# A change to a kernel

A Trainium2 kernel in Tile for eight cores. Each change is traced through the code before it is run; then its result is given, and at the end why.

## The reference

~~~python
import math
import jax, jax.numpy as jnp
from jax import lax
import numpy as np
D_MODEL = 1024
BATCH = 1
SEQ = 1024
DEPTH = 1
HEAD_DIM = 64
N_ATTN_HEADS = 8
ATTN_WIDTH = N_ATTN_HEADS * HEAD_DIM
LRU_WIDTH = D_MODEL - ATTN_WIDTH
N_LRU_BLOCKS = 8
LRU_BLOCK = LRU_WIDTH // N_LRU_BLOCKS
MIX_WIDTH = ATTN_WIDTH + LRU_WIDTH
IN_WIDTH = 3 * ATTN_WIDTH + 2 * LRU_WIDTH
CONV_WIDTH = 4
LRU_C = 8.0
D_FF = 4 * D_MODEL
BLOCK_Q = 128
EPS = 1e-6
kernel_name = 'hymba_style_rglru_stickbreaking_block'
def rms_norm(x, g):
    xf = x.astype(jnp.float32)
    y = xf * lax.rsqrt(jnp.mean(xf * xf, axis=-1, keepdims=True) + EPS)
    return (y * g.astype(jnp.float32)).astype(x.dtype)
def causal_depthwise_conv(u, w, b):
    S = u.shape[1]
    up = jnp.pad(u, ((0, 0), (CONV_WIDTH - 1, 0), (0, 0)))
    out = b
    for k in range(CONV_WIDTH):
        out = out + up[:, k:k + S] * w[k]
    return out
def _linear_rec_combine(left, right):
    a1, b1 = left
    a2, b2 = right
    return a1 * a2, a2 * b1 + b2
def rg_lru(u, w_rg, b_rg, w_ig, b_ig, lam):
    B, S, _ = u.shape
    ub = u.reshape(B, S, N_LRU_BLOCKS, LRU_BLOCK)
    r = jax.nn.sigmoid(jnp.einsum('bsnc,ncd->bsnd', ub, w_rg) + b_rg.reshape(N_LRU_BLOCKS, LRU_BLOCK))
    i = jax.nn.sigmoid(jnp.einsum('bsnc,ncd->bsnd', ub, w_ig) + b_ig.reshape(N_LRU_BLOCKS, LRU_BLOCK))
    r = r.reshape(B, S, LRU_WIDTH).astype(jnp.float32)
    i = i.reshape(B, S, LRU_WIDTH).astype(jnp.float32)
    log_a = -LRU_C * r * jax.nn.softplus(-lam.astype(jnp.float32))
    a = jnp.exp(log_a)
    mult = jnp.sqrt(-jnp.expm1(2.0 * log_a))
    bterm = mult * (i * u.astype(jnp.float32))
    _, h = lax.associative_scan(_linear_rec_combine, (a, bterm), axis=1)
    return h.astype(u.dtype)
def stick_breaking_attention(q, k, v):
    S = q.shape[1]
    scale = 1.0 / math.sqrt(HEAD_DIM)
    qf = q.astype(jnp.float32)
    kf = k.astype(jnp.float32)
    vf = v.astype(jnp.float32)
    outs = []
    for blk in range(S // BLOCK_Q):
        q0 = blk * BLOCK_Q
        end = q0 + BLOCK_Q
        z = jnp.einsum('bqhd,bkhd->bhqk', qf[:, q0:end], kf[:, :end]) * scale
        qpos = q0 + jnp.arange(BLOCK_Q)[:, None]
        kpos = jnp.arange(end)[None, :]
        mask = kpos < qpos
        log_one_minus = jnp.where(mask, jax.nn.log_sigmoid(-z), 0.0)
        suffix = lax.cumsum(log_one_minus, axis=3, reverse=True) - log_one_minus
        log_w = jax.nn.log_sigmoid(z) + suffix
        w = jnp.where(mask, jnp.exp(log_w), 0.0)
        outs.append(jnp.einsum('bhqk,bkhd->bqhd', w, vf[:, :end]))
    return jnp.concatenate(outs, axis=1).astype(v.dtype)
def hybrid_mixer(h, w_in, conv_w, conv_b, w_rg, b_rg, w_ig, b_ig, lam, q_norm_g, k_norm_g, w_out):
    B, S, _ = h.shape
    proj = h @ w_in
    q, k, v, xl, gl = jnp.split(proj, [ATTN_WIDTH, 2 * ATTN_WIDTH, 3 * ATTN_WIDTH, 3 * ATTN_WIDTH + LRU_WIDTH], axis=-1)
    q = rms_norm(q.reshape(B, S, N_ATTN_HEADS, HEAD_DIM), q_norm_g)
    k = rms_norm(k.reshape(B, S, N_ATTN_HEADS, HEAD_DIM), k_norm_g)
    v = v.reshape(B, S, N_ATTN_HEADS, HEAD_DIM)
    attn = stick_breaking_attention(q, k, v).reshape(B, S, ATTN_WIDTH)
    xl = causal_depthwise_conv(xl, conv_w, conv_b)
    lru = rg_lru(xl, w_rg, b_rg, w_ig, b_ig, lam) * jax.nn.gelu(gl)
    return jnp.concatenate([attn, lru], axis=-1) @ w_out
def sq_relu_mlp(h, w_up, w_down):
    return jnp.square(jax.nn.relu(h @ w_up)) @ w_down
def setup_float32(seed: int = 0) -> dict:
    key = jax.random.key(0)
    ks = jax.random.split(key, 17)
    f32 = jnp.float32
    nrm = lambda kk, shape, s: jax.random.normal(kk, shape, f32) * s
    a0 = jax.random.uniform(ks[10], (DEPTH, LRU_WIDTH), f32, minval=0.9, maxval=0.999)
    return {
        'x': jax.random.normal(ks[0], (BATCH, SEQ, D_MODEL), f32),
        'norm1_g': 1.0 + nrm(ks[1], (DEPTH, D_MODEL), 0.02),
        'w_in': nrm(ks[2], (DEPTH, D_MODEL, IN_WIDTH), D_MODEL ** -0.5),
        'conv_w': nrm(ks[3], (DEPTH, CONV_WIDTH, LRU_WIDTH), CONV_WIDTH ** -0.5),
        'conv_b': nrm(ks[4], (DEPTH, LRU_WIDTH), 0.01),
        'w_rg': nrm(ks[5], (DEPTH, N_LRU_BLOCKS, LRU_BLOCK, LRU_BLOCK), LRU_BLOCK ** -0.5),
        'b_rg': nrm(ks[6], (DEPTH, LRU_WIDTH), 0.01),
        'w_ig': nrm(ks[7], (DEPTH, N_LRU_BLOCKS, LRU_BLOCK, LRU_BLOCK), LRU_BLOCK ** -0.5),
        'b_ig': nrm(ks[8], (DEPTH, LRU_WIDTH), 0.01),
        'lru_lambda': jnp.log(a0) - jnp.log1p(-a0),
        'q_norm_g': 1.0 + nrm(ks[11], (DEPTH, HEAD_DIM), 0.02),
        'k_norm_g': 1.0 + nrm(ks[12], (DEPTH, HEAD_DIM), 0.02),
        'w_out': nrm(ks[13], (DEPTH, MIX_WIDTH, D_MODEL), MIX_WIDTH ** -0.5),
        'norm2_g': 1.0 + nrm(ks[14], (DEPTH, D_MODEL), 0.02),
        'w_up': nrm(ks[15], (DEPTH, D_MODEL, D_FF), D_MODEL ** -0.5),
        'w_down': nrm(ks[16], (DEPTH, D_FF, D_MODEL), D_FF ** -0.5),
    }
def reference_float32(x, norm1_g, w_in, conv_w, conv_b, w_rg, b_rg, w_ig, b_ig, lru_lambda, q_norm_g, k_norm_g, w_out, norm2_g, w_up, w_down):
    for l in range(DEPTH):
        h = rms_norm(x, norm1_g[l])
        x = x + hybrid_mixer(h, w_in[l], conv_w[l], conv_b[l], w_rg[l], b_rg[l], w_ig[l], b_ig[l],
                             lru_lambda[l], q_norm_g[l], k_norm_g[l], w_out[l])
        h = rms_norm(x, norm2_g[l])
        x = x + sq_relu_mlp(h, w_up[l], w_down[l])
    return x
_drawn_inputs = setup_float32
def setup_float32(seed=0):
    import zlib
    import numpy as np
    out = dict(_drawn_inputs(seed))
    spreads = {}
    factors = {'norm1_g': 4.154,
     'conv_b': 5.414,
     'b_rg': 33.672,
     'b_ig': 31.594,
     'q_norm_g': 8.0,
     'k_norm_g': 8.0,
     'norm2_g': 9.248}
    for name, (base, spread) in spreads.items():
        noise = np.random.default_rng([zlib.crc32(name.encode()), seed]).standard_normal(out[name].shape)
        drawn = base * np.exp(spread * noise) if base else spread * noise
        out[name] = __import__('jax').numpy.asarray(drawn.astype(out[name].dtype))
    for name, factor in factors.items():
        out[name] = (out[name] * factor).astype(out[name].dtype)
    return out
def setup_inputs():
    return {k: jnp.asarray(v).astype(jnp.bfloat16) for k, v in setup_float32(0).items()}
def reference(**inputs):
    out = reference_float32(**{k: v.astype(jnp.float32) for k, v in inputs.items()})
    return jax.tree.map(lambda v: v.astype(jnp.bfloat16), out)
~~~

## The kernel

This version passes the check below.

~~~python
from contextlib import ExitStack
import concourse.bass as bass
import concourse.tile as tile
from concourse import replica_groups as rg
from concourse import mybir
F32 = mybir.dt.float32
BF16 = mybir.dt.bfloat16
ALU = mybir.AluOpType
ACT = mybir.ActivationFunctionType
AX = mybir.AxisListType
_N_CORES = 8
EPS = 1e-6
ALL = ("core_a", "core_b", "hbm")
def input_shard_spec():
    return {
        "conv_w": (None, None, ALL),
        "conv_b": (None, ALL),
        "b_rg": (None, ALL),
        "b_ig": (None, ALL),
        "lru_lambda": (None, ALL),
        "w_rg": (None, ALL, None, None),
        "w_ig": (None, ALL, None, None),
        "w_out": (None, None, "hbm"),
        "w_up": (None, None, "hbm"),
        "w_down": (None, "hbm", None),
    }
def rev(ap):
    a = [list(d) for d in ap.ap]
    step, num = a[-1]
    a[-1] = [-step, num]
    return bass.AP(tensor=ap.tensor, offset=ap.offset + step * (num - 1), ap=a)
def kernel(tc, ins, outs):
    nc = tc.nc
    out = outs[0][0]
    x = ins["x"][0]
    w_in = ins["w_in"][0]
    w_out = ins["w_out"][0]
    w_up = ins["w_up"][0]
    w_down = ins["w_down"][0]
    V, S, G, T, Y = nc.vector, nc.scalar, nc.gpsimd, nc.tensor, nc.sync
    with ExitStack() as es:
        cst = es.enter_context(tc.sbuf_pool(name="cst", bufs=1))
        l1 = es.enter_context(tc.sbuf_pool(name="l1", bufs=1))
        wk = es.enter_context(tc.sbuf_pool(name="wk", bufs=2))
        sm = es.enter_context(tc.sbuf_pool(name="sm", bufs=2))
        ps = es.enter_context(tc.psum_pool(name="ps", bufs=2))
        pid_y = Y.partition_id()
        es.enter_context(tc.manual_schedule())
        S.preload_act_table_set("sigmoid_and_others")
        hT = [cst.tile([128, 8, 8, 64], BF16, name=f"hT{c}") for c in range(2)]
        mixr = [cst.tile([128, 8, 128], BF16, name=f"mixr{c}") for c in range(2)]
        wz = l1.tile([128, 512], BF16, tag="fin", name="wz")
        V.memset(wz[:], 0.0)
        ident = cst.tile([128, 128], BF16, name="ident")
        mask = cst.tile([128, 128], BF16, name="mask")
        G.memset(ident[:], 1.0)
        G.memset(mask[:], 0.0)
        G.affine_select(out=ident[:], in_=ident[:], pattern=[[-1, 128]], compare_op=ALU.is_equal, fill=0.0, base=0, channel_multiplier=1)
        G.affine_select(out=mask[:], in_=mask[:], pattern=[[-1, 128]], compare_op=ALU.is_gt, fill=-1e30, base=0, channel_multiplier=1)
        mhalf = cst.tile([128, 4], F32, name="mhalf")
        V.memset(mhalf[:], -0.5)
        lnb = cst.tile([128, 1], F32, name="lnb")
        V.memset(lnb[:], 1e-18)
        Ib = []
        for b in range(2):
            t = cst.tile([128, 1025], F32, name=f"I{b}")
            V.memset(t[:, 1024:1025], 1.0)
            Ib.append(t)
        X = [cst.tile([128, 259], BF16, name=f"X{c}") for c in range(2)]
        V.memset(X[0][64:128, 0:3], 0.0)
        wrg = cst.tile([128, 128], BF16, name="wrg")
        wig = cst.tile([128, 128], BF16, name="wig")
        V.memset(wrg[:], 0.0)
        V.memset(wig[:], 0.0)
        xown = l1.tile([128, 1024], BF16, tag="x2b", name="xown")
        for c in range(2):
            Y.dma_start(out=xown[c * 64:(c + 1) * 64, :], in_=x[bass.ds(pid_y * 64 + c * 512, 64), :])
        prow1 = cst.tile([8, 128], BF16, name="prow1")
        Y.dma_start(out=prow1[:], in_=ins["norm1_g"][0].rearrange("(r c) -> r c", c=128))
        win = cst.tile([128, 8, 5, 64], BF16, name="win")
        w_in_v = w_in.rearrange("(k p) c -> p k c", p=128)
        for j in (3, 4, 0, 1, 2):
            Y.dma_start(out=win[:, :, j, :], in_=w_in_v[:, :, bass.ds(pid_y * 64 + j * 512, 64)])
        def dup(ap):
            r = ap.shape[0]
            return ap.unsqueeze(1).to_broadcast([r, 2, 64])
        prow = cst.tile([18, 128], BF16, name="prow")
        def prd(a, b):
            return prow[a:b, :].rearrange("r (h c) -> r h c", h=2)
        for r, nm in ((12, "conv_b"), (13, "b_rg"), (14, "b_ig"), (15, "lru_lambda"), (16, "q_norm_g"), (17, "k_norm_g")):
            G.dma_start(out=prd(r, r + 1), in_=dup(ins[nm][:, :]))
        Y.dma_start(out=prd(8, 12), in_=dup(ins["conv_w"][0]))
        own = (pid_y % 2) * 512
        half = [own, 512 - own]
        for e in range(2):
            Y.dma_start(out=prow[4 * e:4 * e + 4, :], in_=ins["norm2_g"][0, bass.ds(half[e], 512)].rearrange("(r c) -> r c", c=128))
        for t, nm in ((wrg, "w_rg"), (wig, "w_ig")):
            for h in range(2):
                Y.dma_start(out=t[h * 64:(h + 1) * 64, h * 64:(h + 1) * 64], in_=ins[nm][0, 0])
        res = [hT[c][:].rearrange("p r k t -> p r (k t)") for c in range(2)]
        x2s = [cst.tile([128, 512], BF16, name=f"x2s{c}") for c in range(2)]
        dns = [cst.tile([128, 512], BF16, name=f"dns{c}") for c in range(2)]
        shared = [t[:] for t in hT + mixr + x2s + dns]
        cc = es.enter_context(tc.collective(replica_groups=[list(range(8))], shared_outs=shared, sems=12))
        sems = list(cc.sems)
        def warm(n, nm):
            t = ps.tile([128, 512], F32, tag="z", name=nm)
            for _ in range(n):
                T.matmul(t[:], lhsT=wz[:, 0:128], rhs=wz[:], start=True, stop=True)
        warm(8, "warm0")
        ss = cst.tile([128, 4], F32, name="ss")
        jk = [sm.tile([128, 512], BF16, tag="sq", name=f"jk{b}") for b in range(2)]
        S.activation(jk[0][:], xown[:, 0:512], ACT.Square, accum_out=ss[:, 0:1])
        V.scalar_tensor_tensor(out=jk[1][:], in0=xown[:, 512:1024], scalar=1.0, in1=xown[:, 512:1024], op0=ALU.mult, op1=ALU.mult, accum_out=ss[:, 1:2])
        V.tensor_tensor(out=ss[:, 2:3], in0=ss[:, 0:1], in1=ss[:, 1:2], op=ALU.add)
        V.tensor_scalar(out=ss[:, 2:3], in0=ss[:, 2:3], scalar1=1.0 / 1024, scalar2=EPS, op0=ALU.mult, op1=ALU.add)
        G.tensor_tensor(out=ss[:, 3:4], in0=ss[:, 2:3], in1=mhalf[:, 0:1], op=ALU.pow)
        dg = cst.tile([128, 128], BF16, name="dg")
        V.tensor_scalar(out=dg[:], in0=ident[:], scalar1=ss[:, 3:4], scalar2=None, op0=ALU.mult)
        hown = l1.tile([128, 2, 8, 64], BF16, tag="h2", name="hown")
        hps = [ps.tile([128, 4, 2, 64], F32, tag="mm", bufs=3, name=f"hps{b}") for b in range(2)]
        for k in range(8):
            T.matmul(hps[k // 4][:, k % 4].rearrange("p c t -> p (c t)"), lhsT=xown[:, k * 128:(k + 1) * 128], rhs=dg[:], start=True, stop=True)
        pp1_ps = ps.tile([128, 8], BF16, tag="ms", bufs=1, name="pp1_ps")
        T.transpose(pp1_ps[:], prow1[:], ident[0:8, 0:8])
        warm(4, "warm1")
        pp_ps = ps.tile([128, 18], BF16, tag="ms", bufs=1, name="pp_ps")
        T.transpose(pp_ps[:], prow[:], ident[0:18, 0:18])
        warm(8, "warm2")
        for c in range(2):
            V.tensor_copy(out=hown[:, c, 0:4, :], in_=hps[0][:, :, c, :])
            S.copy(hown[:, c, 4:8, :], hps[1][:, :, c, :])
            inc = cc.remote_dma_broadcast_einops(hT[c][:].rearrange("p r k t -> p r (k t)"), hown[:, c].rearrange("p k t -> p (k t)"), remote_sem=sems[c], repeat="R p f -> S p R f")
            cc.wait_inc(sems[c], inc, acquire=[hT[c][:]])
        scr3 = cst.tile([1, 4], F32, name="scr3")
        scr2 = cst.tile([1, 4], F32, name="scr2")
        scr = cst.tile([1, 8], BF16, name="scr")
        xo = [cst.tile([128, 512], BF16, name=f"xo{c}") for c in range(2)]
        wo = cst.tile([128, 8, 512], BF16, name="wo")
        wu = cst.tile([128, 8, 2048], BF16, name="wu")
        wd = cst.tile([128, 16, 1024], BF16, name="wd")
        def load_wu(n):
            for e in range(2):
                Y.dma_start(out=wu[:, 4 * e:4 * e + 4, n * 512:(n + 1) * 512], in_=w_up[bass.ds(half[e], 512), n * 512:(n + 1) * 512].rearrange("(k p) f -> p k f", p=128))
        def load_wd(e, q):
            Y.dma_start(out=wd[:, 8 * q:8 * q + 8, e * 512:(e + 1) * 512], in_=w_down[q * 1024:(q + 1) * 1024, bass.ds(half[e], 512)].rearrange("(m p) d -> p m d", p=128))
        def late_weights():
            Y.dma_start(out=scr2[:], in_=live["st", 1, 0][0:1, 0, :])
            load_wu(3)
        def last_weights():
            Y.dma_start(out=scr3[:], in_=live["x2", 0][0:1, 0:4])
            for e in (1, 0):
                for q in range(2):
                    load_wd(e, q)
        pp1 = cst.tile([128, 8], F32, name="pp1")
        V.tensor_copy(out=pp1[:], in_=pp1_ps[:])
        for k in range(8):
            V.tensor_scalar(out=win[:, k], in0=win[:, k], scalar1=pp1[:, k:k + 1], scalar2=None, op0=ALU.mult)
        pp = cst.tile([128, 18], F32, name="pp")
        V.tensor_copy(out=pp[:], in_=pp_ps[:])
        gqk = cst.tile([128, 1], F32, name="gqk")
        bh = cst.tile([128, 2], F32, name="bh")
        dcv = cst.tile([128, 4, 128], BF16, name="dcv")
        sp2 = cst.tile([128, 1], F32, name="sp2")
        nsp4 = cst.tile([128, 1], F32, name="nsp4")
        def params():
            V.tensor_tensor(out=gqk[:], in0=pp[:, 16:17], in1=pp[:, 17:18], op=ALU.mult)
            V.tensor_scalar(out=bh[:], in0=pp[:, 13:15], scalar1=0.5, scalar2=None, op0=ALU.mult)
            for k in range(4):
                V.tensor_scalar(out=dcv[:, k, :], in0=ident[:], scalar1=pp[:, 8 + k:9 + k], scalar2=None, op0=ALU.mult)
            S.activation(sp2[:], pp[:, 15:16], ACT.Softplus, scale=-1.0)
            S.preload_act_table_set("sigmoid_and_others")
            V.tensor_scalar(out=sp2[:], in0=sp2[:], scalar1=2.0, scalar2=None, op0=ALU.mult)
            V.tensor_scalar(out=nsp4[:], in0=sp2[:], scalar1=-2.0, scalar2=None, op0=ALU.mult)
        vt = cst.tile([128, 8, 64], BF16, name="vt")
        qT = cst.tile([64, 1024], BF16, name="qT")
        kT = cst.tile([64, 1024], BF16, name="kT")
        mix = [cst.tile([128, 4, 2, 128], BF16, name=f"mix{c}") for c in range(2)]
        gls = [cst.tile([128, 256], BF16, name=f"gl{c}") for c in range(2)]
        carry = cst.tile([128, 4], F32, name="carry")
        live = {}
        def hr(c, *hs):
            for h in hs:
                t = wk.tile([128, 8, 4, 64], BF16, tag="hr", name=f"hr{c}{h}")
                V.tensor_copy(out=t[:], in_=hT[c][:, 4 * h:4 * h + 4].rearrange("p r k t -> p k r t"))
                live["hr", c, h] = t
        def xg_mm(c, k0=0, k1=8):
            if k0 == 0:
                live["xg", c] = ps.tile([128, 512], F32, tag="mm", bufs=3, name=f"xg{c}")
            xg = live["xg", c]
            for k in range(k0, k1):
                T.matmul(xg[:], lhsT=win[:, k, 3:5, :].rearrange("p j c -> p (j c)"), rhs=hT[c][:, :, k, :], start=(k == 0), stop=(k == 7))
        def xg_ev(c):
            Xc, xg = X[c], live["xg", c]
            V.tensor_copy(out=Xc[0:64, 0:259], in_=xg[0:64, 253:512])
            if c == 0:
                V.tensor_copy(out=X[1][64:128, 0:3], in_=xg[0:64, 509:512])
        def xg_ev2(c):
            Xc, xg = X[c], live["xg", c]
            S.copy(Xc[64:128, 3:259], xg[0:64, 0:256])
            S.copy(gls[c][0:64, :], xg[64:128, 256:512])
            S.copy(gls[c][64:128, :], xg[64:128, 0:256])
        def qkv_mm(c, h, *tiles):
            i = 4 * c + 2 * h
            t = live["hr", c, h]
            if ("pj", c, h) not in live:
                live["pj", c, h] = ps.tile([128, 2, 256], F32, tag="mm", bufs=3, name=f"pj{i}")
            pj = live["pj", c, h]
            for a in tiles or range(2):
                for k in range(8):
                    T.matmul(pj[:, a, 0:192], lhsT=t[:, k, 2 * a:2 * a + 2, :].rearrange("p r t -> p (r t)"), rhs=win[:, k, 0:3, :].rearrange("p j c -> p (j c)"), start=(k == 0), stop=(k == 7))
        def qkv_sq(c, h):
            i = 4 * c + 2 * h
            pj = live["pj", c, h]
            sq = sm.tile([128, 2, 128], F32, tag="sq", name=f"sq{i}")
            S.activation(sq[:], pj[:, :, 0:128], ACT.Square)
            live["sq", c, h] = sq
        def qkv_v(c, h):
            i = 4 * c + 2 * h
            S.copy(vt[:, i:i + 2, :], live["pj", c, h][:, :, 128:192])
        def qkv_st(c, h):
            i = 4 * c + 2 * h
            st = sm.tile([128, 2, 4], F32, tag="st", name=f"st{i}")
            V.tensor_reduce(out=st[:, 0, :], in_=live["sq", c, h][:].rearrange("p a (j b) -> p (a j) b", j=2), axis=AX.X, op=ALU.add)
            V.tensor_scalar(out=st[:, 0, :], in0=st[:, 0, :], scalar1=64.0 * EPS, scalar2=None, op0=ALU.add)
            live["st", c, h] = st
        def qkv_pow(c, h):
            st = live["st", c, h]
            G.tensor_tensor(out=st[:, 1, :], in0=st[:, 0, :], in1=mhalf[:], op=ALU.pow)
        def qk_n(c, h):
            i = 4 * c + 2 * h
            pj, st = live["pj", c, h], live["st", c, h]
            qk = sm.tile([128, 2, 2, 64], BF16, tag="qk", name=f"qk{i}")
            V.tensor_tensor(out=qk[:], in0=pj[:, :, 0:128].rearrange("p a (j b) -> p a j b", j=2), in1=st[:, 1, :].rearrange("p (a j) -> p a j", a=2).unsqueeze(3).to_broadcast([128, 2, 2, 64]), op=ALU.mult)
            live["qk", c, h] = qk
        def qk_t(c, h):
            i = 4 * c + 2 * h
            qk = live["qk", c, h]
            qkT = ps.tile([128, 2, 128], BF16, tag="ms", bufs=1, name=f"qkT{i}")
            live["qkT", c, h] = qkT
            for a in range(2):
                T.transpose(qkT[:, a, :], qk[:, a].rearrange("p j b -> p (j b)"), ident[:])
            V.tensor_scalar(out=qT[:, i * 128:(i + 2) * 128], in0=qkT[0:64].rearrange("p a t -> p (a t)"), scalar1=gqk[0:64, :], scalar2=None, op0=ALU.mult)
        def k_ev(c, h):
            i = 4 * c + 2 * h
            qkT = live["qkT", c, h]
            S.copy(kT[:, i * 128:(i + 2) * 128], qkT[64:128].rearrange("p a t -> p (a t)"))
        def Z(i):
            n = (i + 1) * 128
            s = wk.tile([128, 1024], F32, tag="s", name=f"s{i}")
            for k0 in range(0, n, 512):
                m = min(512, n - k0)
                z = ps.tile([128, 512], F32, tag="z", name=f"z{i}_{k0}")
                last = k0 + m == n
                T.matmul(z[:, 0:m], lhsT=qT[:, i * 128:(i + 1) * 128], rhs=kT[:, k0:k0 + m], start=True, stop=not last)
                if last:
                    T.matmul(z[:, m - 128:m], lhsT=ident[:], rhs=mask[:], start=False, stop=True)
                live["z", i, k0] = z
            live["s", i] = s
        def SG(i):
            n = (i + 1) * 128
            for k0 in range(0, n, 512):
                m = min(512, n - k0)
                S.activation(live["s", i][:, k0:k0 + m], live["z", i, k0][:, 0:m], ACT.Sigmoid, scale=-8.0)
        def SC(i):
            n = (i + 1) * 128
            o = 1024 - n
            I = Ib[i % 2]
            sr = rev(live["s", i][:, 0:n])
            V.tensor_tensor_scan(out=rev(I[:, o:1024]), data0=sr, data1=sr, initial=1.0, op0=ALU.mult, op1=ALU.min)
            w = wk.tile([128, 1024], BF16, tag="w", name=f"w{i}")
            G.tensor_tensor(out=w[:, 0:n], in0=I[:, o + 1:1025], in1=I[:, o:1024], op=ALU.subtract)
            live["w", i] = w
        def W(i):
            w = live["w", i]
            tp = ps.tile([128, 8, 128], BF16, tag="tp", name=f"wtp{i}")
            for k in range(i + 1):
                T.transpose(tp[:, k, :], w[:, k * 128:(k + 1) * 128], ident[:])
            live["wtp", i] = tp
        def WE(i, eng=None):
            tp = live["wtp", i]
            wT = wk.tile([128, 8, 128], BF16, tag="wT", name=f"wT{i}")
            if eng is V:
                V.tensor_copy(out=wT[:, 0:i + 1], in_=tp[:, 0:i + 1])
            else:
                S.copy(wT[:, 0:i + 1], tp[:, 0:i + 1])
            live["wT", i] = wT
        def PV(i):
            c, wT = i // 4, live["wT", i]
            po = ps.tile([64, 128], F32, tag="ms", bufs=1, name=f"po{i}")
            for k in range(i + 1):
                T.matmul(po[:], lhsT=vt[:, k, :], rhs=wT[:, k, :], start=(k == 0), stop=(k == i))
            live["po", i] = po
        def MX(i):
            c, po = i // 4, live["po", i]
            S.copy(mix[c][0:64, i % 4, :, :], po[:].unsqueeze(1).to_broadcast([64, 2, 128]))
        def lt(nm, c, dt=F32):
            t = l1.tile([128, 256], dt, tag=nm, name=f"{nm}{c}")
            live[nm, c] = t
            return t
        def lru_u(c):
            gl, Xc = gls[c][:], X[c]
            u_ps = ps.tile([128, 256], F32, tag="z", name=f"u_ps{c}")
            for k in range(4):
                T.matmul(u_ps[:], lhsT=dcv[:, k, :], rhs=Xc[:, k:k + 256], start=(k == 0), stop=(k == 3))
            u = lt("u", c, BF16)
            S.activation(u[:], u_ps[:], ACT.Identity, bias=pp[:, 12:13])
        def lru_g2(c):
            gl = gls[c][:]
            g2 = lt("g2", c)
            S.activation(g2[:], gl, ACT.Square, scale=0.044715 ** 0.5)
            V.scalar_tensor_tensor(out=g2[:], in0=g2[:], scalar=1.0, in1=gl, op0=ALU.add, op1=ALU.mult)
        def lru_g(c):
            u = live["u", c]
            ri = ps.tile([128, 2, 256], F32, tag="z", name=f"ri{c}")
            T.matmul(ri[:, 0, :], lhsT=wrg[:], rhs=u[:], start=True, stop=True)
            T.matmul(ri[:, 1, :], lhsT=wig[:], rhs=u[:], start=True, stop=True)
            live["ri", c] = ri
        def lru_r(c):
            ri = live["ri", c]
            S.activation(lt("tr", c)[:], ri[:, 0, :], ACT.Tanh, bias=bh[:, 0:1], scale=0.5)
            S.activation(lt("ti", c)[:], ri[:, 1, :], ACT.Tanh, bias=bh[:, 1:2], scale=0.5)
        def lru_t(c):
            S.activation(lt("th", c)[:], live["tr", c][:], ACT.Tanh, bias=sp2[:], scale=sp2[:])
        def lru_tg(c):
            tg = lt("tg", c)
            S.activation(tg[:], live["g2", c][:], ACT.Tanh, scale=(2.0 / 3.141592653589793) ** 0.5)
        def lru_v(c):
            b = lt("b", c)
            V.scalar_tensor_tensor(out=b[:], in0=live["ti", c][:], scalar=1.0, in1=live["u", c][:], op0=ALU.add, op1=ALU.mult)
        def lru_vg(c):
            tg = live["tg", c]
            V.scalar_tensor_tensor(out=tg[:], in0=tg[:], scalar=1.0, in1=gls[c][:], op0=ALU.add, op1=ALU.mult)
        def lru_e(c):
            th, l1t, l2t, a, sq = live["th", c], lt("l1t", c), lt("l2t", c), lt("a", c), lt("sqt", c)
            S.preload_act_table_set("natural_log_exp_and_others")
            S.activation(l1t[:], th[:], ACT.Ln, bias=lnb[:])
            S.activation(l2t[:], th[:], ACT.Ln, bias=1.0)
            S.activation(a[:], live["tr", c][:], ACT.Exp, scale=nsp4[:], bias=nsp4[:])
        def lru_e2(c):
            l1t, l2t = live["l1t", c], live["l2t", c]
            V.scalar_tensor_tensor(out=l1t[:], in0=l1t[:], scalar=0.5, in1=l2t[:], op0=ALU.mult, op1=ALU.subtract)
        def lru_f(c):
            S.activation(live["sqt", c][:], live["l1t", c][:], ACT.Exp)
        def tanh_set():
            S.preload_act_table_set("sigmoid_and_others")
        def lru_h(c):
            a, b, sq, tg = live["a", c], live["b", c], live["sqt", c], live["tg", c]
            V.scalar_tensor_tensor(out=b[:], in0=b[:], scalar=0.5, in1=sq[:], op0=ALU.mult, op1=ALU.mult)
            h = lt("h", c)
            init = 0.0 if c == 0 else carry[64:128, 1:2]
            V.tensor_tensor_scan(out=h[64:128, :], data0=a[64:128, :], data1=b[64:128, :], initial=init, op0=ALU.mult, op1=ALU.add)
            V.tensor_copy(out=carry[0:64, 0:1], in_=h[64:128, 255:256])
            for q in range(2):
                sl = slice(64 * (1 - q), 64 * (1 - q) + 64)
                if q == 1:
                    V.tensor_tensor_scan(out=h[sl, :], data0=a[sl, :], data1=b[sl, :], initial=carry[0:64, 0:1], op0=ALU.mult, op1=ALU.add)
                    if c == 0:
                        V.tensor_copy(out=carry[64:128, 1:2], in_=h[0:64, 255:256])
                for e in range(2):
                    (G if q == 0 else V).tensor_tensor(out=mix[c][64:128, 2 * q:2 * q + 2, e, :], in0=h[sl, :].rearrange("p (a b) -> p a b", a=2), in1=tg[sl, :].rearrange("p (a b) -> p a b", a=2), op=ALU.mult)
        def send(peer, sem, dst, src, acquire):
            for arm in tc.SwitchCoreId(engines=(mybir.EngineType.Pool,), n=128):
                r = arm.logical % 8
                phys = [rg.logical_to_physical_core_id(arm.logical - r + q) for q in range(8)]
                mask = lambda q: rg.get_dma_mask_from_physical(phys[q], phys[peer(q)])
                pa = rg.PhysicalAddress.from_phys(phys[peer(r)])
                cc.remote_dma(dst(r), src, remote_sem=sem, pid=pa.pnc, routing_id=pa.rid, dma_engine_mask=mask(r))
                n = sum(bin(mask(q)).count("1") for q in range(8) if peer(q) == r)
                if n:
                    cc.wait_inc(sem, n, acquire=[acquire])
        def sibling(r):
            return r ^ 1
        def a2a(c):
            inc = cc.remote_dma_broadcast_einops(mixr[c][:], mix[c][:].rearrange("p a b t -> p (a b t)"), remote_sem=sems[2 + c], rearrange="R p (S t) -> S p R t")
            cc.wait_inc(sems[2 + c], inc, acquire=[mixr[c][:]])
        def y_mm(c):
            y = ps.tile([128, 512], F32, tag="mm", bufs=3, name=f"y{c}")
            T.matmul(y[:], lhsT=ident[:], rhs=xo[c][:], start=True, stop=False)
            for k in range(8):
                T.matmul(y[:], lhsT=mixr[c][:, k, :], rhs=wo[:, k, :], start=False, stop=(k == 7))
            live["y", c] = y
            live["x2", c] = wk.tile([128, 512], F32, tag="hr", name=f"x2{c}")
            live["x2b", c] = l1.tile([128, 512], BF16, tag="x2b", name=f"x2b{c}")
            live["h2", c] = l1.tile([128, 8, 128], BF16, tag="h2", name=f"h2{c}")
            live["s2", c] = sm.tile([128, 4], F32, tag="s2", name=f"s2{c}")
        def y_b(c):
            S.copy(live["x2b", c][:], live["y", c][:])
        def y_send(c):
            send(sibling, sems[4 + c], lambda r: x2s[c][:], live["x2b", c][:], x2s[c][:])
        def y_x(c):
            S.copy(live["x2", c][:], live["y", c][:])
        def y_sq(c, e):
            jk = sm.tile([128, 512], BF16, tag="sq", name=f"jk{c}{e}")
            S.activation(jk[:], (x2s[c] if e else live["x2", c])[:], ACT.Square, accum_out=live["s2", c][:, e:e + 1])
        def y_t(c, e):
            tp = live["htp", c, e] = ps.tile([128, 4, 128], BF16, tag="tp", name=f"htp{c}{e}")
            src = x2s[c] if e else live["x2b", c]
            for k in range(4):
                T.transpose(tp[:, k, :], src[:, k * 128:(k + 1) * 128], ident[:])
        def y_h(c, e):
            V.tensor_tensor(out=live["h2", c][:, 4 * e:4 * e + 4, :], in0=live["htp", c, e][:], in1=pp[:, 4 * e:4 * e + 4].unsqueeze(2).to_broadcast([128, 4, 128]), op=ALU.mult)
        def up_mm(c, n):
            h2 = live["h2", c]
            if n == 0:
                live["actT", c] = l1.tile([128, 16, 128], BF16, tag="actT", name=f"actT{c}")
            up = ps.tile([128, 4, 128], F32, tag="mm", bufs=3, name=f"up{c}{n}")
            for j in range(4):
                m = 4 * n + j
                for k in range(8):
                    T.matmul(up[:, j, :], lhsT=wu[:, k, m * 128:(m + 1) * 128], rhs=h2[:, k, :], start=(k == 0), stop=(k == 7))
            live["up", c, n] = up
        def up_ev(c, n):
            ru = wk.tile([128, 4, 128], BF16, tag="ru", name=f"ru{c}{n}")
            S.activation(ru[:], live["up", c, n][:], ACT.Relu)
            live["ru", c, n] = ru
        def up_a(c, n):
            ru = live["ru", c, n]
            V.tensor_tensor(out=live["actT", c][:, 4 * n:4 * n + 4, :], in0=ru[:], in1=ru[:], op=ALU.mult)
        def r2_v(c):
            s2 = live["s2", c]
            r2 = sm.tile([128, 2], F32, tag="r2", name=f"r2{c}")
            V.tensor_tensor(out=r2[:, 0:1], in0=s2[:, 0:1], in1=s2[:, 1:2], op=ALU.add)
            V.tensor_scalar(out=r2[:, 0:1], in0=r2[:, 0:1], scalar1=1.0 / 1024, scalar2=EPS, op0=ALU.mult, op1=ALU.add)
            V.reciprocal(out=r2[:, 1:2], in_=r2[:, 0:1])
            live["r2", c] = r2
        def dn_mm(c, e, c0=0, c1=512, m0=0, m1=16):
            if (c, e, c0) not in live:
                live[c, e, c0] = ps.tile([128, c1 - c0], F32, tag="mm", bufs=3, name=f"dn{c}{e}{c0}")
            for m in range(m0, m1):
                T.matmul(live[c, e, c0][:], lhsT=live["actT", c][:, m, :], rhs=wd[:, m, e * 512 + c0:e * 512 + c1], start=(m == 0), stop=(m == 15))
        def dn_sib(c):
            po = wk.tile([128, 512], BF16, tag="po", name=f"po{c}")
            V.tensor_scalar(out=po[:], in0=live[c, 1, 0][:], scalar1=live["r2", c][:, 1:2], scalar2=None, op0=ALU.mult)
            send(sibling, sems[6 + c], lambda r: dns[c][:], po[:], dns[c][:])
        def dn_pre(c):
            x2 = live["x2", c]
            V.tensor_tensor(out=x2[:], in0=x2[:], in1=dns[c][:], op=ALU.add)
        def dn_own(c, c0=0, c1=512):
            fo = wk.tile([128, c1 - c0], BF16, tag="fo", name=f"fo{c}{c0}")
            V.scalar_tensor_tensor(out=fo[:], in0=live[c, 0, c0][:], scalar=live["r2", c][:, 1:2], in1=live["x2", c][:, c0:c1], op0=ALU.mult, op1=ALU.add)
            part = res[c].rearrange("p r f -> p (r f)")[:, 8 * c0:8 * c1].rearrange("p (r f) -> p r f", r=8)
            send(lambda r: 0, sems[8 + 2 * c + (c0 > 0)], lambda r: part[:, r], fo[:], part)
            live["part", c, c0] = part
        def store(c, c0=0, c1=512):
            part = live["part", c, c0].rearrange("p (a b) f -> p a b f", b=2)
            for b in range(2):
                (S if b else Y).dma_start(out=out[c * 512:(c + 1) * 512, b * 512 + c0:b * 512 + c1].rearrange("(a p) f -> p a f", p=128), in_=part[:, :, b])
        hr(0, 0, 1)
        Y.dma_start(out=scr[0:1, 0:1], in_=live["hr", 0, 0][0:1, 0, 0, 0:1])
        for c in range(2):
            Y.dma_start(out=xo[c][:], in_=x[bass.ds((pid_y // 2) * 128 + c * 512, 128), bass.ds(own, 512)])
        for h in range(2):
            Y.dma_start(out=wo[h * 64:(h + 1) * 64], in_=w_out[h * 512:(h + 1) * 512, :].rearrange("(k p) d -> p k d", p=64))
        for n in range(3):
            load_wu(n)
        xg_mm(0)
        params()
        xg_ev(0)
        xg_ev2(0)
        qkv_mm(0, 0)
        qkv_sq(0, 0)
        qkv_st(0, 0)
        qkv_pow(0, 0)
        qkv_v(0, 0)
        lru_u(0)
        qkv_mm(0, 1)
        hr(1, 0, 1)
        lru_g(0)
        qkv_sq(0, 1)
        lru_r(0)
        xg_mm(1, 0, 4)
        qkv_st(0, 1)
        qkv_pow(0, 1)
        qk_n(0, 0)
        qk_t(0, 0)
        k_ev(0, 0)
        qkv_v(0, 1)
        xg_mm(1, 4, 8)
        Z(0)
        Z(1)
        SG(0)
        SG(1)
        qk_n(0, 1)
        qk_t(0, 1)
        k_ev(0, 1)
        SC(0)
        qkv_mm(1, 0, 0)
        lru_t(0)
        SC(1)
        Z(2)
        Z(3)
        SG(2)
        lru_g2(0)
        SG(3)
        lru_tg(0)
        lru_v(0)
        qkv_mm(1, 0, 1)
        SC(2)
        W(0)
        lru_e(0)
        SC(3)
        W(1)
        WE(0, V)
        WE(1, V)
        qkv_mm(1, 1, 0)
        W(2)
        lru_e2(0)
        WE(2)
        PV(0)
        PV(1)
        qkv_mm(1, 1, 1)
        W(3)
        lru_f(0)
        MX(0)
        MX(1)
        PV(2)
        WE(3)
        lru_vg(0)
        xg_ev(1)
        lru_h(0)
        MX(2)
        PV(3)
        MX(3)
        a2a(0)
        warm(6, "warm3")
        qkv_sq(1, 0)
        qkv_sq(1, 1)
        qkv_st(1, 0)
        late_weights()
        qkv_pow(1, 0)
        qkv_st(1, 1)
        qkv_pow(1, 1)
        xg_ev2(1)
        qkv_v(1, 0)
        qkv_v(1, 1)
        lru_u(1)
        warm(3, "warm4")
        tanh_set()
        qk_n(1, 0)
        qk_n(1, 1)
        y_mm(0)
        y_b(0)
        y_send(0)
        qk_t(1, 0)
        k_ev(1, 0)
        lru_g(1)
        qk_t(1, 1)
        k_ev(1, 1)
        y_x(0)
        last_weights()
        y_t(0, 0)
        y_h(0, 0)
        lru_r(1)
        Z(4)
        SG(4)
        SC(4)
        y_t(0, 1)
        Z(5)
        y_h(0, 1)
        SG(5)
        SC(5)
        lru_t(1)
        up_mm(0, 0)
        lru_g2(1)
        lru_tg(1)
        Z(6)
        up_ev(0, 0)
        SG(6)
        W(4)
        SC(6)
        up_a(0, 0)
        WE(4)
        up_mm(0, 1)
        Z(7)
        up_ev(0, 1)
        SG(7)
        lru_v(1)
        SC(7)
        W(5)
        PV(4)
        lru_e(1)
        up_mm(0, 2)
        up_a(0, 1)
        WE(5)
        lru_e2(1)
        MX(4)
        lru_f(1)
        up_ev(0, 2)
        lru_vg(1)
        lru_h(1)
        up_a(0, 2)
        W(6)
        PV(5)
        up_mm(0, 3)
        WE(6)
        MX(5)
        up_ev(0, 3)
        up_a(0, 3)
        W(7)
        PV(6)
        WE(7)
        MX(6)
        y_sq(0, 0)
        y_sq(0, 1)
        r2_v(0)
        dn_mm(0, 1, m1=8)
        PV(7)
        MX(7)
        a2a(1)
        dn_mm(0, 1, m0=8)
        dn_sib(0)
        y_mm(1)
        y_b(1)
        y_send(1)
        y_x(1)
        dn_mm(0, 0, m1=8)
        y_t(1, 0)
        y_h(1, 0)
        dn_pre(0)
        dn_mm(0, 0, m0=8)
        y_t(1, 1)
        y_h(1, 1)
        dn_own(0)
        up_mm(1, 0)
        up_ev(1, 0)
        up_a(1, 0)
        store(0)
        y_sq(1, 0)
        y_sq(1, 1)
        up_mm(1, 1)
        up_ev(1, 1)
        up_a(1, 1)
        r2_v(1)
        up_mm(1, 2)
        up_ev(1, 2)
        up_a(1, 2)
        up_mm(1, 3)
        up_ev(1, 3)
        up_a(1, 3)
        dn_mm(1, 1)
        dn_sib(1)
        dn_mm(1, 0, 0, 256)
        dn_mm(1, 0, 256, 512)
        dn_pre(1)
        dn_own(1, 0, 256)
        dn_own(1, 256, 512)
        store(1, 0, 256)
        store(1, 256, 512)
~~~

## The check

Each version is built for the chip and then run in the instruction-level simulator with its race detector on. The run must end, and the outputs must be finite and agree with the reference within bounds. A version can fail by a data race, a semaphore race, a deadlock, NaN or inf, wrong values, a read of memory that it has not written, or a refusal by the build. The simulator fills memory that was never written with NaN and refuses most reads of bytes that still belong to an earlier tile. Tile gives a tile its slot at its first write; tiles of one tag take their slots in the order in which the code first writes them, while other ready work may be reordered; a deadlock over slots is found when the kernel is built. The race detector takes semaphore waits and drains, with what follows from them, as order. Queue order serves between TensorE's matmuls and transposes, except in the row-tile case below; on another engine it does not order a compute instruction's write after an earlier compute instruction's read, whatever the distance. It also counts as data races, when nothing orders them, two engines on one PSUM bank and 32-partition quadrant, reads included; two matmuls from different row tiles of one tiling mode into one bank and quadrant; and two Pool instructions in which different Q7 cores both read or both write the same 16 partitions, the cores being counted from each operand's start partition. A wait on an engine's compute instruction covers its earlier compute instructions. Most reads of SBUF or PSUM bytes last written under another tensor's name are refused, padding included.

## Change 1, to the kernel above

~~~diff
--- before.py
+++ after.py
@@ -286,14 +286,14 @@
                 S.copy(wT[:, 0:i + 1], tp[:, 0:i + 1])
             live["wT", i] = wT
         def PV(i):
-            c, wT = i // 4, live["wT", i]
-            po = ps.tile([64, 128], F32, tag="ms", bufs=1, name=f"po{i}")
+            wT, j = live["wT", i], i % 2
+            if j == 0:
+                live["po", i // 2] = ps.tile([64, 2, 128], F32, tag="ms", bufs=1, name=f"po{i}")
+            po = live["po", i // 2]
             for k in range(i + 1):
-                T.matmul(po[:], lhsT=vt[:, k, :], rhs=wT[:, k, :], start=(k == 0), stop=(k == i))
-            live["po", i] = po
-        def MX(i):
-            c, po = i // 4, live["po", i]
-            S.copy(mix[c][0:64, i % 4, :, :], po[:].unsqueeze(1).to_broadcast([64, 2, 128]))
+                T.matmul(po[:, j, :], lhsT=vt[:, k, :], rhs=wT[:, k, :], start=(k == 0), stop=(k == i))
+        def MX(g):
+            S.copy(mix[g // 2][0:64, 2 * (g % 2):2 * (g % 2) + 2, :, :], live["po", g][:].unsqueeze(2).to_broadcast([64, 2, 2, 128]))
         def lt(nm, c, dt=F32):
             t = l1.tile([128, 256], dt, tag=nm, name=f"{nm}{c}")
             live[nm, c] = t
@@ -309,6 +309,8 @@
             gl = gls[c][:]
             g2 = lt("g2", c)
             S.activation(g2[:], gl, ACT.Square, scale=0.044715 ** 0.5)
+        def lru_g2v(c):
+            gl, g2 = gls[c][:], live["g2", c]
             V.scalar_tensor_tensor(out=g2[:], in0=g2[:], scalar=1.0, in1=gl, op0=ALU.add, op1=ALU.mult)
         def lru_g(c):
             u = live["u", c]
@@ -400,16 +402,17 @@
                 T.transpose(tp[:, k, :], src[:, k * 128:(k + 1) * 128], ident[:])
         def y_h(c, e):
             V.tensor_tensor(out=live["h2", c][:, 4 * e:4 * e + 4, :], in0=live["htp", c, e][:], in1=pp[:, 4 * e:4 * e + 4].unsqueeze(2).to_broadcast([128, 4, 128]), op=ALU.mult)
-        def up_mm(c, n):
+        def up_mm(c, n, *es):
             h2 = live["h2", c]
-            if n == 0:
+            if ("actT", c) not in live:
                 live["actT", c] = l1.tile([128, 16, 128], BF16, tag="actT", name=f"actT{c}")
-            up = ps.tile([128, 4, 128], F32, tag="mm", bufs=3, name=f"up{c}{n}")
-            for j in range(4):
+            if ("up", c, n) not in live:
+                live["up", c, n] = ps.tile([128, 4, 128], F32, tag="mm", bufs=3, name=f"up{c}{n}")
+            up = live["up", c, n]
+            for e, j in ([(0, 0)] if es == (0,) else [(1, 0)] + [(None, j) for j in range(1, 4)] if es else [(None, j) for j in range(4)]):
                 m = 4 * n + j
-                for k in range(8):
+                for k in range(8) if e is None else range(4 * e, 4 * e + 4):
                     T.matmul(up[:, j, :], lhsT=wu[:, k, m * 128:(m + 1) * 128], rhs=h2[:, k, :], start=(k == 0), stop=(k == 7))
-            live["up", c, n] = up
         def up_ev(c, n):
             ru = wk.tile([128, 4, 128], BF16, tag="ru", name=f"ru{c}{n}")
             S.activation(ru[:], live["up", c, n][:], ACT.Relu)
@@ -465,35 +468,37 @@
         qkv_v(0, 0)
         lru_u(0)
         qkv_mm(0, 1)
-        hr(1, 0, 1)
+        hr(1, 0)
         lru_g(0)
         qkv_sq(0, 1)
         lru_r(0)
+        qk_n(0, 0)
+        qk_t(0, 0)
         xg_mm(1, 0, 4)
         qkv_st(0, 1)
         qkv_pow(0, 1)
-        qk_n(0, 0)
-        qk_t(0, 0)
         k_ev(0, 0)
         qkv_v(0, 1)
-        xg_mm(1, 4, 8)
+        lru_t(0)
         Z(0)
         Z(1)
         SG(0)
         SG(1)
+        lru_g2(0)
+        xg_mm(1, 4, 8)
+        hr(1, 1)
         qk_n(0, 1)
+        SC(0)
         qk_t(0, 1)
         k_ev(0, 1)
-        SC(0)
+        SC(1)
         qkv_mm(1, 0, 0)
-        lru_t(0)
-        SC(1)
+        lru_tg(0)
         Z(2)
         Z(3)
         SG(2)
-        lru_g2(0)
         SG(3)
-        lru_tg(0)
+        lru_g2v(0)
         lru_v(0)
         qkv_mm(1, 0, 1)
         SC(2)
@@ -504,28 +509,27 @@
         WE(0, V)
         WE(1, V)
         qkv_mm(1, 1, 0)
+        PV(0)
+        PV(1)
         W(2)
         lru_e2(0)
-        WE(2)
-        PV(0)
-        PV(1)
-        qkv_mm(1, 1, 1)
-        W(3)
+        WE(2, V)
         lru_f(0)
         MX(0)
-        MX(1)
+        W(3)
         PV(2)
         WE(3)
+        qkv_sq(1, 0)
         lru_vg(0)
         xg_ev(1)
         lru_h(0)
-        MX(2)
         PV(3)
-        MX(3)
+        qkv_mm(1, 1, 1)
+        MX(1)
         a2a(0)
+        qkv_sq(1, 1)
         warm(6, "warm3")
-        qkv_sq(1, 0)
-        qkv_sq(1, 1)
+        tanh_set()
         qkv_st(1, 0)
         late_weights()
         qkv_pow(1, 0)
@@ -535,102 +539,106 @@
         qkv_v(1, 0)
         qkv_v(1, 1)
         lru_u(1)
-        warm(3, "warm4")
-        tanh_set()
         qk_n(1, 0)
-        qk_n(1, 1)
-        y_mm(0)
-        y_b(0)
-        y_send(0)
         qk_t(1, 0)
         k_ev(1, 0)
         lru_g(1)
+        lru_r(1)
+        qk_n(1, 1)
+        warm(2, "warm4")
+        y_mm(0)
         qk_t(1, 1)
+        y_b(0)
+        y_send(0)
         k_ev(1, 1)
+        Z(4)
+        SG(4)
+        y_t(0, 0)
+        y_h(0, 0)
         y_x(0)
         last_weights()
-        y_t(0, 0)
-        y_h(0, 0)
-        lru_r(1)
-        Z(4)
-        SG(4)
+        up_mm(0, 0, 0)
+        Z(5)
+        SG(5)
         SC(4)
+        up_mm(0, 1, 0)
         y_t(0, 1)
-        Z(5)
         y_h(0, 1)
-        SG(5)
         SC(5)
         lru_t(1)
-        up_mm(0, 0)
+        up_mm(0, 0, 1)
         lru_g2(1)
+        lru_g2v(1)
         lru_tg(1)
+        up_ev(0, 0)
+        up_mm(0, 1, 1)
         Z(6)
-        up_ev(0, 0)
         SG(6)
+        up_ev(0, 1)
         W(4)
         SC(6)
         up_a(0, 0)
         WE(4)
-        up_mm(0, 1)
+        up_mm(0, 2)
         Z(7)
-        up_ev(0, 1)
         SG(7)
         lru_v(1)
         SC(7)
         W(5)
         PV(4)
         lru_e(1)
-        up_mm(0, 2)
         up_a(0, 1)
         WE(5)
+        lru_vg(1)
         lru_e2(1)
-        MX(4)
         lru_f(1)
         up_ev(0, 2)
-        lru_vg(1)
+        up_mm(0, 3)
         lru_h(1)
         up_a(0, 2)
         W(6)
         PV(5)
-        up_mm(0, 3)
         WE(6)
-        MX(5)
+        MX(2)
         up_ev(0, 3)
-        up_a(0, 3)
-        W(7)
-        PV(6)
-        WE(7)
-        MX(6)
         y_sq(0, 0)
         y_sq(0, 1)
         r2_v(0)
         dn_mm(0, 1, m1=8)
+        W(7)
+        PV(6)
+        WE(7)
+        up_a(0, 3)
+        dn_mm(0, 1, m0=8, m1=12)
         PV(7)
-        MX(7)
+        MX(3)
         a2a(1)
-        dn_mm(0, 1, m0=8)
+        dn_mm(0, 1, m0=12)
         dn_sib(0)
+        dn_mm(0, 0, m1=4)
         y_mm(1)
         y_b(1)
         y_send(1)
         y_x(1)
-        dn_mm(0, 0, m1=8)
+        dn_mm(0, 0, m0=4, m1=8)
         y_t(1, 0)
         y_h(1, 0)
         dn_pre(0)
         dn_mm(0, 0, m0=8)
         y_t(1, 1)
+        dn_own(0)
+        up_mm(1, 0, 0)
         y_h(1, 1)
-        dn_own(0)
-        up_mm(1, 0)
+        up_mm(1, 1, 0)
+        up_mm(1, 0, 1)
         up_ev(1, 0)
         up_a(1, 0)
+        y_sq(1, 0)
         store(0)
-        y_sq(1, 0)
-        y_sq(1, 1)
-        up_mm(1, 1)
+        up_mm(1, 1, 1)
         up_ev(1, 1)
         up_a(1, 1)
+        y_sq(1, 1)
         r2_v(1)
         up_mm(1, 2)
         up_ev(1, 2)
~~~

### Trace

1. Hunks, in order.
 - PV/MX: `po` becomes `[64, 2, 128]` F32 (1 KiB of one bank, tag "ms", bufs=1), shared by two query blocks; `MX(g)` copies two blocks at once into `mix`.
 - `lru_g2` is split: the ACT Square stays, and the V `scalar_tensor_tensor` becomes `lru_g2v`.
 - `up_mm` gains `*es`: j=0 can be accumulated in two halves of k (0-3, 4-7). Tag "mm".
 - Schedule, chunk 0: `hr(1, 0)` and `hr(1, 1)` are separated; `qk_n`, `qk_t`, `lru_t`, `lru_g2`, `lru_tg`, `xg_mm(1, 4, 8)`, `SC` and PV/MX move; `WE(2)` goes to V; `tanh_set` and `qkv_sq(1, *)` move.
 - Schedule, chunk 1: `lru_r(1)`, `y_*`, split `up_mm`, split `dn_mm`, `MX(2)`, `MX(3)`, `lru_vg(1)` and `y_sq` move; warm4 drops from 3 to 2.

2. PV/MX indices. i=0: j=0, group 0. i=1: j=1, group 0. i=5: group 2, j=1. i=7: group 3, j=1. `mix[g // 2][0:64, 2 * (g % 2):...]` for g=2 gives mix[1], rows 0-1, which are blocks 4 and 5; for g=3 rows 2-3, blocks 6 and 7. `unsqueeze(2)` turns `[64, 2, 128]` into `[64, 2, 1, 128]`, broadcast over e to `[64, 2, 2, 128]`, matching the destination. Calls are MX(0) after PV(1), MX(1) after PV(3), MX(2) after PV(5), MX(3) after PV(7). All eight blocks are covered before `a2a(0)` and `a2a(1)`.

3. Does PV(1)'s start spoil PV(0)'s sum? The Trainium skill's PSUM page says a `first_mm` clears bits, not data, over the bank for the written quadrants. PV(0)'s group is closed by then (k == i), so its data stay. PV(5)'s start likewise follows PV(4)'s last matmul. Closed.

4. "ms" with one slot, order of first writes after `pp1_ps` and `pp_ps`: qkT(0,0), qkT(0,1), po0, po1, qkT(1,0), qkT(1,1), po2, po3. Each predecessor's last reader comes first: `k_ev(0, 0)` before `qk_t(0, 1)`; MX(0) before PV(2); MX(1) before `qk_t(1, 0)`; `k_ev(1, 1)` before PV(4); MX(2) before PV(6). No cycle.

5. `up_mm` halves. `up_mm(0, 0, 0)`: es == (0,), list [(0, 0)], k = 0..3, start at k=0. `up_mm(0, 1, 0)` opens another tile, another bank. `up_mm(0, 0, 1)`: (1, 0) runs k = 4..7 with stop at 7, then j=1..3 in full. Does a start in the same bank fall between the halves? The starts of j=1..3 come only after j=0 ends. The first halves read h2 entries 0-3, written by `y_h(c, 0)`, which precedes both; `y_h(0, 1)` precedes the second halves, and `y_h(1, 1)` precedes `up_mm(1, 1, 0)` and `up_mm(1, 0, 1)`. With `es == ()` the list is all four j with full k. Sums are right.

6. "mm", three slots: xg1, pj(1,0), pj(1,1), y0, up00, up01, up02, up03, dn01, dn00, y1, up10, up11. y0 needs xg1 freed: `xg_ev2(1)` is earlier. up00 and up01 need pj(1,0), pj(1,1) freed: `qk_n(1, 0)` and `qk_n(1, 1)` are earlier. up02 needs y0 freed: `y_x(0)`. up03 needs `up_ev(0, 0)`; dn01 `up_ev(0, 1)`; dn00 `up_ev(0, 2)`; y1 `up_ev(0, 3)`; up10 `dn_sib(0)`; up11 `y_x(1)`. All stand earlier in the code.

7. Other tags. "wT": `WE(2, V)` takes wT0's slot, and PV(0) now comes before it. "hr": hr10 takes hr00 (read by `qkv_mm(0, 0)`), hr11 takes hr01 (read by `qkv_mm(0, 1)`); both come earlier, and x2 of chunk 0 takes hr10 after `qkv_mm(1, 0, 1)`. "z": `lru_r(1)` frees ri1 before Z(4) asks for both slots. "w": w2's write on Pool waits for W(0) on TensorE, whose inputs w0 and slots do not depend on w2; no cycle. "ru": `up_ev(0, 3)` reuses ru01 after `up_a(0, 1)`.

8. `dn_mm(0, 1)` runs m 0-7, 8-11, 12-15, start at 0 and stop at 15. actT entries 12-15 come from `up_a(0, 3)`, issued before them. `dn_mm(0, 0)`: 0-3, 4-7, 8-15. y1 is another tile, so its start touches another bank. Complete.

9. Activation sets. `lru_e(0)` selects the ln/exp set after SG(3) and `lru_tg(0)`; `tanh_set` follows `lru_f(0)` and precedes `lru_r(1)` and SG(4). `lru_e(1)` follows SG(7) and `lru_tg(1)`. Squares and copies between them are filler functions of every set by the Trainium skill's ScalarE page. Nothing wrong.

10. The `lru_g2` split, chunk 0. Does `lru_g2v(0)` come before the reader of g2? New order: `lru_g2(0)` after SG(1); ...; `qkv_mm(1, 0, 0)`; `lru_tg(0)`; Z(2), Z(3), SG(2), SG(3); `lru_g2v(0)`; `lru_v(0)`. The old call of `lru_tg(0)` after SG(3) is removed. So `S.activation(tg[:], live["g2", c][:], ACT.Tanh, ...)` is issued while g2 holds only 0.044715·gl². Tile derives dependencies from the order of the code: the Tanh is read-after-write on the Square, and the V op is write-after-read on the Tanh. The V result `(g2 + 1)*gl` then has no reader; g2 is next written by `lru_g2(1)`.

11. Chunk 1 for contrast: `lru_g2(1)`, `lru_g2v(1)`, `lru_tg(1)` in that order, correct. Only chunk 0, tokens 0-511, is affected.

12. Size of the error. tg should be tanh(0.798·gl·(1 + 0.044715·gl²)); it becomes tanh(0.798·0.044715·gl²), never negative. With norm1_g near 4.15 and w_in scaled by 1/sqrt(1024), gl spreads about 4. At gl = -4 the right value is about -1, so the gate `(tg + 1)*gl` is about 0. Now tanh(0.57) is about 0.52 and the gate is about -6. At gl = +4 the gate is about 6 instead of 8. This multiplies h in `lru_h(0)`, goes into `mix[0]`, through w_out and the MLP. The error is of the order of the LRU signal itself for half the sequence. All values stay finite, and g2 was written by the Square, so no unwritten read arises.

13. Weighing: slots, PSUM groups and the split matmuls close; no unordered access or refused operand was found. The reversed pair `lru_tg(0)` before `lru_g2v(0)` is certain on every schedule. The forecast is a run that ends with finite but wrong outputs for the first chunk.

Verdict before the run: it gives wrong values (chance of passing: 3 in 100).

### Result

The version gave wrong values.

~~~text
AssertionError: relative error 5.390136e-01 > 2e-2
assert 0.539013608134988 < 0.02
~~~

## Trying a fix

Steps 10 to 12 already found this fault: `lru_tg(0)` stands before `lru_g2v(0)`, and the message's relative error 5.390136e-01 against 2e-2 is the wrong finite gate there. A repair must put the Vector product before the Tanh; moving `lru_g2v(0)` up keeps the earlier `lru_tg(0)`.

~~~diff
--- before.py
+++ after.py
@@ -494,4 +494,5 @@
         SC(1)
         qkv_mm(1, 0, 0)
+        lru_g2v(0)
         lru_tg(0)
         Z(2)
@@ -499,5 +500,4 @@
         SG(2)
         SG(3)
-        lru_g2v(0)
         lru_v(0)
         qkv_mm(1, 0, 1)
~~~

The Tanh of chunk 0 now reads `(g2 + 1)*gl`, as chunk 1 does. It waits for the Vector queue past `SC(1)`, which needs only `SG(1)` and earlier work, so no cycle arises. No tile or byte is added and the first writes of each tag keep their order. The remaining risk is a second fault in the long reordering that the wrong values hid; slots, PSUM groups and activation sets give no sign of one. Chance of passing: 90 in 100.

The patched version passed the check.

The run confirms the order `lru_g2v(0)` then `lru_tg(0)`; the patched version was not run on a chip. The patch cures the fault and keeps the early Tanh, which now waits for the Vector product. Moving `lru_tg(0)` below the old `lru_g2v(0)` would also serve.

"needs only `SG(1)` and earlier work" is false of the queue ahead, which also holds `hr(1, 1)`, `qk_n(0, 1)` and the evacuation in `qk_t(0, 1)`; none waits for the Tanh.

## Why change 1 failed

The deciding rule is Tile's tracing: dependencies follow the order in which the code writes the calls, so a write placed after a read is ordered after it and the read gets the older bytes. Before the change one helper, `lru_g2`, issued the Square and the Vector product together, so no order of the calls could put a reader between them. A chip would compute the same wrong values, since the program itself orders them; not run there.

The trace in hindsight. Step 10 decided it by following `live["g2", c]` through the reordered calls; steps 11 and 12 bounded it to chunk 0 and sized it, and the numbers recount.

Step 9 goes too far in "Squares and copies between them are filler functions of every set by the Trainium skill's ScalarE page": the fillers listed there are relu, copy, identity and abs, so for the Squares the step rested on inference. The kernel before the change already ran `qkv_sq(1, 0)` between `lru_e(0)` and `tanh_set()`. The patched version still does, and it passed the check.

The pass settles for the check the doubts over slots, shared `po` and split `up_mm`, none of which the patch touches.

To carry over. When a helper is split in two and its parts are scheduled separately, find every reader of the buffer and check that the second part is called before the first reader that needs its result, for each chunk on its own: Tile orders a late write after the read without complaint.
